# A change to a kernel

A Trainium2 kernel in raw Bass. Each change is traced through the code before it is run; then its result is given, and at the end why.

## The inputs

From the reference program:

~~~python
D_MODEL = 1024
BATCH = 1
SEQ = 1024
DEPTH = 1
DEC_BATCH = 1
DEC_SEQ = 256
PAST_LEN = 128
D_MIX = D_MODEL
HEAD_DIM = 64
D_ATTN = D_MIX // 2
N_HEADS = D_ATTN // HEAD_DIM
N_KV_HEADS = 2
Q_PER_KV = N_HEADS // N_KV_HEADS
D_KV = N_KV_HEADS * HEAD_DIM
D_CONV = D_MIX - D_ATTN
CONV_WIDTH = 31
CONV_PAD = CONV_WIDTH // 2
D_IN = D_ATTN + 2 * D_KV + 2 * D_CONV
N_EXPERTS = 16
CAPACITY_FACTOR = 2
D_EXPERT = D_MODEL
GRID_W = 64
ROPE_THETA = 10000.0
ROPE_AXIS_DIM = HEAD_DIM // 2
Q_BLOCK = 128
EPS = 1e-6
kernel_name = "hybrid_conformer_axialgqa_ec_moe_encoder"
_drawn_inputs = setup_inputs
def setup_inputs(seed: int = 0) -> dict:
    key = jax.random.key(seed)
    ks = jax.random.split(key, 24)
    f32 = jnp.float32
    nrm = lambda k, shape, sc: jax.random.normal(k, shape, f32) * sc
    D = D_MODEL
    return {
        "x_prompt": nrm(ks[0], (BATCH, SEQ, D), 1.0),
        "x_sample": nrm(ks[1], (DEC_BATCH, DEC_SEQ, D), 1.0),
        "c_prompt": nrm(ks[2], (BATCH, D), 1.0),
        "c_sample": nrm(ks[3], (DEC_BATCH, D), 1.0),
        "ada_w": nrm(ks[4], (DEPTH, D, 6 * D), 0.5 * D ** -0.5),
        "ada_b": nrm(ks[5], (DEPTH, 6 * D), 0.02),
        "norm_mix": 1.0 + nrm(ks[6], (DEPTH, D), 0.05),
        "w_in": nrm(ks[7], (DEPTH, D, D_IN), D ** -0.5),
        "q_norm": 1.0 + nrm(ks[8], (DEPTH, HEAD_DIM), 0.05),
        "k_norm": 1.0 + nrm(ks[9], (DEPTH, HEAD_DIM), 0.05),
        "conv_w": nrm(ks[10], (DEPTH, CONV_WIDTH, 1, D_CONV), CONV_WIDTH ** -0.5),
        "conv_b": nrm(ks[11], (DEPTH, D_CONV), 0.02),
        "conv_ln_g": 1.0 + nrm(ks[12], (DEPTH, D_CONV), 0.05),
        "conv_ln_b": nrm(ks[13], (DEPTH, D_CONV), 0.02),
        "w_out": nrm(ks[14], (DEPTH, D_MIX, D), D_MIX ** -0.5),
        "norm_ffn": 1.0 + nrm(ks[15], (DEPTH, D), 0.05),
        "w_router": nrm(ks[16], (DEPTH, D, N_EXPERTS), D ** -0.5),
        "w_gate": nrm(ks[17], (DEPTH, N_EXPERTS, D, D_EXPERT), D ** -0.5),
        "w_up": nrm(ks[18], (DEPTH, N_EXPERTS, D, D_EXPERT), D ** -0.5),
        "w_down": nrm(ks[19], (DEPTH, N_EXPERTS, D_EXPERT, D), D_EXPERT ** -0.5),
    }
def setup_inputs(seed=0):
    import zlib
    import numpy as np
    out = dict(_drawn_inputs(seed))
    spreads = {}
    factors = {'ada_b': 3.94,
     'norm_mix': 6.786,
     'q_norm': 8.0,
     'k_norm': 8.0,
     'conv_b': 8.0,
     'conv_ln_g': 7.046,
     'conv_ln_b': 8.0,
     'norm_ffn': 5.212}
    for name, (base, spread) in spreads.items():
        noise = np.random.default_rng([zlib.crc32(name.encode()), seed]).standard_normal(out[name].shape)
        drawn = base * np.exp(spread * noise) if base else spread * noise
        out[name] = __import__('jax').numpy.asarray(drawn.astype(out[name].dtype))
    for name, factor in factors.items():
        out[name] = (out[name] * factor).astype(out[name].dtype)
    return out
~~~

## The kernel

This version passes the check below. Parts that the changes do not touch are left out, as marked.

~~~python
from contextlib import ExitStack
import numpy as np
import concourse.bass as bass
from concourse import mybir
F32 = mybir.dt.float32
F32R = mybir.dt.float32r
U32 = mybir.dt.uint32
ACT = mybir.ActivationFunctionType
ALU = mybir.AluOpType
AX = mybir.AxisListType
P = 128
D = 1024
KC = D // P
SP_TOK, SS_TOK = 1024, 256
TOK = SP_TOK + SS_TOK
NT = TOK // P
NPAIR = NT // 2
HD = 64
NH = 8
NKV = 2
QPK = NH // NKV
DA = NH * HD
DKV = NKV * HD
DC = D - DA
CC = DC // P
TAPS = 31
PAD = TAPS // 2
D_IN = DA + 2 * DKV + 2 * DC
NQKV = DA + 2 * DKV
NE = 16
CAP_P = 2 * SP_TOK // NE
CAP_S = 2 * SS_TOK // NE
CAP = CAP_P + CAP_S
EPS = 1e-6
LOWEST = -1.0
A_PROMPT = PAD
A_SAMPLE = PAD + SP_TOK + 2 * PAD
A_LEN = A_SAMPLE + SS_TOK + PAD
A_ROW = A_LEN + 4
C_SAMPLE = SP_TOK + 2 * PAD
FIRST = 3 * P
SPANS = ((C_SAMPLE, SS_TOK), (0, FIRST), (FIRST, SP_TOK - FIRST))
PROMPT_TILES = SP_TOK // P
SHIFT1, SCALE1, GATE1, SHIFT2, SCALE2, GATE2 = (i * KC for i in range(6))
ADA_BLOCK = 512
STRIP = 32
ADA_SETS = ((SHIFT1, 4), (GATE1, 4), (SCALE2, 4))
ROW_C, ROW_NMIX, ROW_NFFN, ROW_CB, ROW_LG, ROW_LB, ROW_AB = 0, 16, 24, 32, 36, 40, 44
ROWS = ROW_AB + 48
def encoder_layer(nc, x_p, x_s, c_p, c_s, ada_w, ada_b, norm_mix, w_in, q_norm, k_norm, conv_w, conv_b,
                  ln_g, ln_b, w_out, norm_ffn, w_router, w_gate, w_up, w_down, rope_cos, rope_sin,
                  y_p, y_s):
    xn_p = nc.dram_tensor("xn_prompt", (SP_TOK, D), F32).ap()
    xn_s = nc.dram_tensor("xn_sample", (SS_TOK, D), F32).ap()
# ... lines 55 to 60 left out
    def put(name, shape, dt, offset):
        return nc.alloc_sbuf_tensor_at(name, shape, dt, offset=offset)
    def keep(name, shape, dt=F32):
        n = int(np.prod(shape[1:])) * 4
        t = put(name, shape, dt, at["small"])
        at["small"] += (n + 31) // 32 * 32
        assert at["small"] <= Z1
        return t
# ... lines 69 to 146 left out
    HALF = SP_TOK // 2
    HT = HALF // P
    LOW2 = 32
    RANKED = LOW2 + NE
    FILLED = 2 * LOW2
    JOINT = FILLED + NE
    JOINT_FROM = (CAP_P - CAP_S) // 8
# ... lines 154 to 165 left out
    NPH = 3
    STREAM = NPH * KC
    RING = STREAM // 2
# ... lines 169 to 191 left out
    with ExitStack() as ctx:
        two = [ctx.enter_context(nc.psum_tensor(f"banks{2 * i}", [P, 2, 512], F32)) for i in range(4)]
        def bank(k):
            return two[k // 2][:, k % 2, :]
        def sem(name):
            return ctx.enter_context(nc.semaphore(name))
# ... lines 198 to 318 left out
        hid_hi_ready = sem("hid_hi_ready")
        hid_lo_ready = sem("hid_lo_ready")
        sil_s_ready = sem("sil_s_ready")
        hid_s_ready = sem("hid_s_ready")
# ... lines 323 to 336 left out
        def order(key, uses):
            turn_at[key] = n_turns[0]
            n_turns[0] += uses
# ... lines 340 to 348 left out
        ON_ACT = 2 * NPAIR - 3
        def turn_bank(p, i):
            return (0, 1, 4, 5)[i] if p == 0 else (turn_at["x", p] + i) % 2
        def group(p):
            return 1 if p == NPAIR - 1 else 0
        def pair(p):
            return (p + NPAIR - 1) % NPAIR
        def tile(q):
            return 2 * pair(q // 2) + q % 2
        def x_rows(p):
            src = x_s[0] if group(p) else x_p[0, 2 * P * p:2 * P * (p + 1), :]
            return src.rearrange("(a q) d -> q a d", q=P)
        def a_cols(p):
            return A_SAMPLE if group(p) else A_PROMPT + 2 * P * p
        def attention_phases():
            n = 0
            prompt, sample = (0, SP_TOK // P), (SP_TOK // P, SS_TOK // P)
            for j, (t0, nt) in ((0, prompt), (0, sample), (1, sample), (1, prompt)):
                yield j, t0, nt, n
                n += nt
        phases = list(attention_phases())
        STEPS = sum(ph[2] for ph in phases)
        HEADS_ALL = STEPS * QPK
        steps = [(j, t0 + l, t0, nt, l) for j, t0, nt, _ in phases for l in range(nt)]
        assert len(steps) == STEPS
        def mixed_by(q):
            return (phases[3][3] + q if q < PROMPT_TILES else phases[2][3] + q - PROMPT_TILES) + 1
        STAT_BANK = (((3, 0, SS_TOK),), ((6, 0, FIRST),), ((4, 0, 512), (5, 512, SP_TOK - FIRST)))
        def tile_parts(t_mix, t_c, q):
            s = 0 if q >= PROMPT_TILES else 1 if q < FIRST // P else 2
            o = P * (q - (PROMPT_TILES, 0, FIRST // P)[s])
            return t_mix[:, :, P * q:P * (q + 1)], t_c[s][:, :, o:o + P]
# ... lines 381 to 384 left out
            def ada_cols(s):
                c, n = ADA_SETS[s]
                return slice(P * c, P * c + ADA_BLOCK * n)
# ... lines 388 to 443 left out
            def load_down(e, before=None):
                for i in range(KC // 2):
                    if before is not None:
                        sp.wait_ge(chunk_used, before + 2 * KC + 2 * i + 2)
                    pair = slice(2 * i, 2 * i + 2)
                    sp.dma_start(raw[2][:, pair, :], down_view[e, :, pair, :]).then_inc(raw_loaded[4 + i // 2], 16)
# ... lines 450 to 487 left out
        def _(pool):
# ... lines 489 to 561 left out
            y_s_strips = y_s[0].rearrange("t (j c) -> (t j) c", j=4)
            def expert(e, more):
                if more:
                    pool.wait_ge(xs_turned, e + 1)
                    pool.wait_ge(x_turned, 2 * e + 2)
                    fetch(e + 1, 4 * e + 4)
                pool.tensor_copy(i_now[:, 2:3], i_top_p[:, bass.ds(e, 1)]).then_inc(idx_copied, 1)
                pool.tensor_copy(i_now[:, 3:4], i_row_s[:, bass.ds(e, 1)]).then_inc(idx_copied, 1)
                pool.wait_ge(idx_copied, 4 * e + (6 if more else 4))
                pool.wait_ge(y_s_ready, e + 1)
                pool.sem_inc(pool_steps, 1)
# ... lines 573 to 584 left out
        def _(act):
# ... lines 586 to 639 left out
            def sigmoid(p, i):
                n = CC * p + i
                act.wait_ge(u_ready, n + 1)
                if n >= 2:
                    act.wait_ge(u_gated, n - 1)
                act.activation(sig[:, n % 2, :], bank(2 + n % 2)[:, 256:512], ACT.Sigmoid).then_inc(sig_ready, 1)
# ... lines 646 to 678 left out
            def squares(s):
                for c in range(CC):
                    act.wait_ge(centred, CC * s + c + 1)
                    act.activation(sq_c[s][:, c, :], c_t[s][:, c, :], ACT.Square).then_inc(squared, 1)
            def root(s):
                act.wait_ge(var_ready, s + 1)
                for b, c0, c1 in STAT_BANK[s]:
                    last = act.activation(rt_c[s][:, c0:c1], bank(b)[:, 0:c1 - c0], ACT.Sqrt, scale=1.0 / DC, bias=eps_col[:, :])
                last.then_inc(root_ready, 1)
            def silu_span(s):
                for c in range(CC):
                    act.wait_ge(scaled, CC * s + c + 1)
                    act.activation(c_t[s][:, c, :], c_t[s][:, c, :], ACT.Silu, scale=cols[:, ROW_LG + c:ROW_LG + c + 1],
                                   bias=cols[:, ROW_LB + c:ROW_LB + c + 1]).then_inc(conv_out, 1)
            def gate_row_out(n):
                act.wait_ge(gate_rows_ready, n + 1)
                act.activation(gate1_row[:, n // 2, 512 * (n % 2):512 * (n % 2) + 512], bank(4 + n % 2), ACT.Copy).then_inc(gate_rows_copied, 1)
# ... lines 696 to 706 left out
            def exponent(n, h, nk):
                act.wait_ge(max_ready, n + 1)
                if n >= 2 * QPK:
                    act.wait_ge(sums_inverted, n // QPK - 1)
                act.activation(probs[:, h % 2, 0:P * nk], two[h % 2][:, :, :].rearrange("p b n -> p (b n)")[:, 0:P * nk], ACT.Exp,
                               bias=negmax[:, h:h + 1], accum_out=sums[:, n // QPK % 2, h:h + 1]).then_inc(probs_ready, 1)
# ... lines 713 to 720 left out
            def inv_rows_out(s):
                act.wait_ge(inv_spread, s + 1)
                if s:
                    act.wait_ge(mixed, s)
                act.activation(inv_rows[:, :, :], bank(6 + s % 2)[:, 256:256 + 2 * P].rearrange("p (c q) -> p c q", c=2), ACT.Copy).then_inc(inv_rows_copied, 1)
            def high_weights(k):
                act.wait_ge(w_out_loaded, 16)
                act.wait_ge(scores_ready, HEADS_ALL)
                act.activation(w_hi[:, k, :], w_out_sb[:, k, :], ACT.Copy).then_inc(w_hi_ready, 1)
# ... lines 730 to 769 left out
            def xn_out(q):
                act.wait_ge(x1_recip, q + 1)
                act.activation(xn2[:, q % 2, :], x1[:, q % 2, :], ACT.Copy, scale=rs_x[:, q:q + 1]).then_inc(xn2_late, 1)
# ... lines 773 to 780 left out
            def logits_out(p):
                act.wait_ge(logits_ready, p + 1)
                act.activation(logits_t[:, 2 * P * p:2 * P * (p + 1)], bank(6)[:, 0:2 * P], ACT.Copy).then_inc(logits_copied, 1)
# ... lines 784 to 795 left out
            def exp_logits(g, v):
                act.wait_ge(router_shifted, g + 1)
                act.activation(v, v, ACT.Exp).then_inc(router_exp, 1)
# ... lines 799 to 812 left out
            def split_high(e, c):
                ph, k = c // KC, c % KC
                act.wait_ge(raw_loaded[c // 4], (32 if ph == 2 else 64) * (e + 1))
                act.wait_ge(chunk_used, STREAM * e + c + 1)
                act.activation(high[c % RING][:, :], raw[ph][:, k, :], ACT.Copy).then_inc(hi_ready, 1)
            def silu_strips(e, h):
                act.wait_ge(strips_done, STREAM * e + KC * (h + 1))
                act.activation(sil_s[2 * CAP_S:4 * CAP_S, h, :], bank(6)[0:2 * CAP_S, 256 * h:256 * h + 256], ACT.Silu).then_inc(sil_s_ready, 1)
            def silu_rows(e, h):
                act.wait_ge(chunk_used, RING + STREAM * e + KC * (h + 1))
                act.activation(hid[:, 512 * h:512 * h + 512], bank(2 * h), ACT.Silu).then_inc(sil_ready, 1)
            def hid_high(e, h):
                act.wait_ge(hid_turned, 2 * e + h + 1)
                act.activation(hid_hi[:, 4 * h:4 * h + 4, :], bank(7).rearrange("p (k q) -> p k q", k=4), ACT.Copy).then_inc(hid_hi_ready, 1)
            def strips_hid(e):
                act.wait_ge(hs_turned, e + 1)
                act.activation(hs_t[:, :, :], bank(7)[:, 0:KC * CAP_S].rearrange("p (k q) -> p k q", k=KC), ACT.Copy).then_inc(hs_copied, 1)
            def strips_x(e):
                act.wait_ge(xs_turned, e + 1)
                for k in range(KC):
                    last = act.activation(xs_t[:, k, :], bank(7)[:, CAP_S * k:CAP_S * (k + 1)], ACT.Identity,
                                          scale=a2[:, k, 1:2], bias=mod[:, SHIFT2 + k, 1:2])
                last.then_inc(xs_scaled, 1)
            def x_high(e, h):
                act.wait_ge(x_scaled, 2 * e + h + 1)
                act.activation(x_hi[:, 4 * h:4 * h + 4, :], x_full[:, 4 * h:4 * h + 4, :], ACT.Copy).then_inc(x_hi_ready, 1)
# ... lines 839 to 849 left out
            silu_strips(0, 0)
            def expert(e, more):
                for c in range(8, 14):
                    split_high(e, c)
# ... lines 854 to 863 left out
                split_high(e, 20)
                if more:
                    strips_x(e + 1)
                split_high(e, 21)
# ... lines 868 to 870 left out
                split_high(e, 23)
                if more:
                    x_high(e + 1, 0)
                    x_high(e + 1, 1)
# ... lines 875 to 883 left out
        def _(pe):
# ... lines 885 to 908 left out
            def mod_turn(s, out):
                r = STRIP * ADA_SETS[s][1]
                pe.wait_ge(rows_copied, s + 1)
                for i in range(4):
                    last = pe.transpose(bank(out)[:, P * i:P * i + r], mod_rows[0:r, P * i:P * (i + 1)], ident[0:r, 0:r])
                last.then_inc(rows_turned, 1)
# ... lines 915 to 996 left out
            def turn_last_q():
                for a in range(2):
                    for i in range(3):
                        turn_q(NPAIR - 1, a, i)
                pe.wait_ge(qkv_copied, 2 * NT)
            def mean(s):
                for c in range(CC):
                    pe.wait_ge(conv_done[s], CC * (TAPS - 1) + c + 1)
                    for b, c0, c1 in STAT_BANK[s]:
                        last = pe.matmul(bank(b)[:, 0:c1 - c0], ones[:, :], c_t[s][:, c, c0:c1], start=(c == 0), stop=(c == CC - 1))
                last.then_inc(mean_ready, 1)
            def variance(s):
                pe.wait_ge(squared, CC * (s + 1))
                for c in range(CC):
                    for b, c0, c1 in STAT_BANK[s]:
                        last = pe.matmul(bank(b)[:, 0:c1 - c0], ones[:, :], sq_c[s][:, c, c0:c1], start=(c == 0), stop=(c == CC - 1))
                last.then_inc(var_ready, 1)
            def mod_row(out, row, c, n):
                return pe.matmul(out, ident[:, row:row + 1].to_broadcast([P, out.shape[0]]), mod_rows[:, c:c + n], start=True, stop=True)
            def gate_row(n):
                g, half = n // 2, n % 2
                if n >= 2:
                    pe.wait_ge(gate_rows_copied, n - 1)
                mod_row(bank(4 + n % 2), STRIP * half + g, 0, 512).then_inc(gate_rows_ready, 1)
# ... lines 1021 to 1113 left out
                        last = pe.matmul(two[q % 2][:, half, :], s, w[:, k, 512 * half:512 * half + 512],
                                         start=(k == 0 and i == 0), stop=(k == KC - 1 and i == 2))
                if half == 1 and k1 == KC:
                    last.then_inc(mix_ready, 1)
            def turn_x1(p):
                pe.wait_ge(x1_ready, 2 * p + 2)
                for i in range(4):
                    n = 4 * p + i
                    if n >= 2:
                        pe.wait_ge(t2_free[n % 2], n // 2)
                    for c in range(2):
                        for a in range(2):
                            last = pe.transpose(bank(4 + n % 2)[:, 256 * c + P * a:256 * c + P * (a + 1)],
                                                x1[:, a, P * (2 * i + c):P * (2 * i + c + 1)], ident[:, :])
                    last.then_inc(t2_ready[n % 2], 1)
            def route(p):
                for b in range(2):
                    pe.wait_ge(t2_free[b], 2 * p + 2)
                if p:
                    pe.wait_ge(logits_copied, p)
                scaled_router = router if group(p) else router_p
                for k in range(KC):
                    j = k % 4
                    last = pe.matmul(bank(6)[STRIP * j:STRIP * (j + 1), 0:2 * P], scaled_router[:, k, :], h2_t[:, k, :],
                                     start=(k < 4), stop=(k >= KC - 4))
                last.then_inc(logits_ready, 1)
            def turn_logits(p):
                pe.wait_ge(logits_copied, p + 1)
                for t in range(2 * p, 2 * p + 2):
                    i = 2 * (t % HT) + t // HT if t < 2 * HT else t
                    last = pe.matmul(bank(7)[:, NE * i:NE * (i + 1)], logits_t[:, P * t:P * (t + 1)], pick[:, :], start=True, stop=True)
                return last
            pe.wait_ge(w_lo_ready, KC)
            pe.wait_ge(mixed, STEPS)
            pe.wait_ge(router_loaded, 16)
            pe.wait_ge(pick_made, 3)
            def make_bias():
                pe.wait_ge(router_split, 4)
                for k in range(KC):
                    last = pe.matmul(bank(7)[:, NE * NT:NE * (NT + 2)], ones[:, :], router_b[:, k, :, :].rearrange("p g e -> p (g e)"),
                                     start=(k == 0), stop=(k == KC - 1))
                last.then_inc(bias_made, 1)
            for p in range(NPAIR - 1):
                project_out(2 * p, 0)
                if p:
                    pe.wait_ge(root_ready, 3)
                    turn_x1(p - 1)
                project_out(2 * p, 1)
                if p == 1:
                    make_bias()
                if p:
                    route(p - 1)
                project_out(2 * p + 1, 0)
                if p:
                    turn_logits(p - 1)
                project_out(2 * p + 1, 1)
            project_out(2 * NPAIR - 2, 0, 0, 6)
            turn_x1(NPAIR - 2)
            project_out(2 * NPAIR - 2, 0, 6, KC)
            route(NPAIR - 2)
            project_out(2 * NPAIR - 2, 1, 0, 2)
            turn_logits(NPAIR - 2).then_inc(logits_turned, 1)
            project_out(2 * NPAIR - 2, 1, 2, KC)
            pe.wait_ge(aff_ready, 1)
            pe.wait_ge(padding_made, 1)
            for i in range(HT):
                last = pe.transpose(bank(6)[0:FILLED, P * i:P * (i + 1)], aff_h[:, i, :, :].rearrange("p h e -> p (h e)"), ident[:, :])
            last.then_inc(aff_turned, 1)
            project_out(2 * NPAIR - 1, 0)
            project_out(2 * NPAIR - 1, 1)
            pe.sem_inc(chunk_used, RING)
            pe.wait_ge(mix_gated, NT - 1)
            for h in range(2):
                mod_row(bank(h), STRIP * (2 + h), 0, 512).then_inc(gate2_made, 1)
            turn_x1(NPAIR - 1)
            pe.wait_ge(aff_copied, 1)
            route(NPAIR - 1)
            turn_logits(NPAIR - 1).then_inc(logits_turned, 1)
            pe.wait_ge(mix_gated, NT)
            for j in range(4):
                last = mod_row(bank(3)[STRIP * j:STRIP * (j + 1), 0:256], STRIP * (2 + j // 2) + 1, 256 * (j % 2), 256)
            last.then_inc(gate2_made, 1)
            pe.wait_ge(aff_ready, 2)
            for t in range(SP_TOK // P, NT):
                o = 256 + P * (t - SP_TOK // P)
                last = pe.transpose(bank(7)[0:NE, o:o + P], aff_r[:, t - SP_TOK // P, :], ident[:, :])
            last.then_inc(aff_turned, 1)
            pe.wait_ge(gate2_ready, 3)
            pe.wait_ge(top_float, 2)
            for i in range(2):
                last = pe.transpose(bank(0)[:, NE * i:NE * (i + 1)], top_s4[:, i, :, :].rearrange("e j q -> e (j q)"), ident[0:NE, 0:NE])
            last.then_inc(top_turned, 1)
            pe.wait_ge(top_float, 4)
            for i in range(2):
                last = pe.transpose(bank(1)[:, RANKED * i:RANKED * (i + 1)], top_p[0:RANKED, i, :], ident[0:RANKED, 0:RANKED])
            last.then_inc(top_turned, 1)
            pe.wait_ge(top_copied, 1)
            pe.wait_ge(flip_made, 2)
            pe.matmul(bank(4)[:, 0:2 * NE], flip[:, :], top_sb[:, :, LOW2:RANKED], start=True, stop=True).then_inc(top_flipped, 1)
            def chunk(e, c, s_hi_k, s_lo_k, b):
                ph, k = c // KC, c % KC
                w_high, w_low = high[c % RING], low[ph][:, k, :]
                pe.wait_ge(hi_ready, STREAM * e + c + 1)
                for h in range(2):
                    half = slice(512 * h, 512 * h + 512)
                    pe.matmul(bank(b + h), s_hi_k, w_high[:, half], start=(k == 0), stop=False)
                    pe.matmul(bank(b + h), s_lo_k, w_high[:, half], start=False, stop=False)
                pe.wait_ge(lo_ready, STREAM * e + c + 1)
                for h in range(2):
                    half = slice(512 * h, 512 * h + 512)
                    last = pe.matmul(bank(b + h), s_hi_k, w_low[:, half], start=False, stop=(k == KC - 1))
                last.then_inc(chunk_used, 1)
            def gate_up(e, h, k):
                chunk(e, KC * h + k, x_hi[:, k, :], x_lo[:, k, :], 2 * h)
            def down(e, k):
                chunk(e, 2 * KC + k, hid_hi[:, k, :], hid_lo[:, k, :], 4)
            def strips(e, ph):
                o = 256 if ph == 1 else 0
                for k in range(KC):
                    c = KC * ph + k
                    if ph < 2:
                        s = xs_t[:, k, :]
                    else:
                        s = hs_t[:, 4 * (k // 4) + 2 * (k % 2) + k % 4 // 2, :]
                    if k % 4 == 0:
                        pe.wait_ge(raw_loaded[c // 4], (32 if ph == 2 else 64) * (e + 1))
                    for j in range(4):
                        last = pe.matmul(bank(6)[STRIP * j:STRIP * (j + 1), o:o + 256], s, raw[ph][:, k, 256 * j:256 * j + 256],
                                         start=(k == 0), stop=(k == KC - 1))
                    last.then_inc(strips_done, 1)
            def turn_hid(e, h):
                pe.wait_ge(hid_ready, 2 * e + h + 1)
                for i in range(4):
                    last = pe.transpose(bank(7)[:, P * i:P * (i + 1)], hid[:, P * (4 * h + i):P * (4 * h + i + 1)], ident[:, :])
                last.then_inc(hid_turned, 1)
            def turn_strips(e):
                pe.wait_ge(hid_s_ready, 2 * e + 2)
                pe.wait_ge(hid_lo_ready, 2 * e + 1)
                pe.sem_inc(pe_steps, 1)
                for h in range(2):
                    for i in range(2):
                        n = 2 * h + i
                        last = pe.transpose(bank(7)[:, 2 * CAP_S * n:2 * CAP_S * (n + 1)], hid_s[:, h, P * i:P * (i + 1)],
                                            ident[0:2 * CAP_S, 0:2 * CAP_S])
                last.then_inc(hs_turned, 1)
            def turn_xs(e):
                pe.wait_ge(gathered_s, 16 * e + 16)
                pe.sem_inc(pe_steps, 1)
                for k in range(KC):
                    last = pe.transpose(bank(7)[:, CAP_S * k:CAP_S * (k + 1)], xg_s[:, P * k:P * (k + 1)], ident[0:CAP_S, 0:CAP_S])
                last.then_inc(xs_turned, 1)
            def turn_x_rows(e):
                pe.wait_ge(gathered_p, 16 * e + 16)
                for h in range(2):
                    for i in range(4):
                        k = 4 * h + i
                        last = pe.transpose(bank(h)[:, P * i:P * (i + 1)], xg_p[:, P * k:P * (k + 1)], ident[:, :])
                    last.then_inc(x_turned, 1)
            def expert(e, more):
                pe.wait_ge(x_lo_ready, 2 * e + 2)
                for k in range(4):
                    gate_up(e, 0, k)
                pe.wait_ge(hid_s_ready, 2 * e + 1)
                strips(e, 1)
                for k in range(4, KC):
                    gate_up(e, 0, k)
                gate_up(e, 1, 0)
                gate_up(e, 1, 1)
                turn_hid(e, 0)
                gate_up(e, 1, 2)
                gate_up(e, 1, 3)
                turn_strips(e)
                gate_up(e, 1, 4)
                pe.wait_ge(hs_copied, e + 1)
                strips(e, 2)
                gate_up(e, 1, 5)
                if more:
                    turn_xs(e + 1)
                gate_up(e, 1, 6)
                gate_up(e, 1, 7)
                pe.wait_ge(y_p_ready, e + 1)
                down(e, 0)
                if more:
                    pe.wait_ge(xs_scaled, e + 2)
                down(e, 1)
                turn_hid(e, 1)
                if more:
                    turn_x_rows(e + 1)
                down(e, 2)
                down(e, 3)
                pe.wait_ge(hid_lo_ready, 2 * e + 2)
                if more:
                    pe.wait_ge(y_s_ready, e + 1)
                    strips(e + 1, 0)
                for k in range(4, KC):
                    down(e, k)
            turn_xs(0)
            turn_x_rows(0)
            pe.wait_ge(xs_scaled, 1)
            strips(0, 0)
            with pe.Fori(0, NE - 1) as e:
                expert(e, True)
            expert(NE - 1, False)
        @block.vector
        def _(dve):
            dve.wait_ge(cols_turned, 1)
            dve.tensor_copy(cols[:, :], bank(0)[:, 0:ROWS]).then_inc(cols_ready, 1)
            dve.tensor_copy(taps[:, :, :], bank(0)[:, 128:128 + CC * TAPS].rearrange("p (c t) -> p c t", c=CC)).then_inc(cols_ready, 1)
            def make_tables():
                dve.wait_ge(gains_loaded, 64)
                dve.tensor_scalar(gains[:, 0, :], gains[:, 0, :], HD ** -0.5, None, ALU.mult).then_inc(gains_scaled, 1)
                dve.wait_ge(gains_scaled, 1)
                dve.tensor_scalar(ngains[:, :, :], gains[:, :, :], -1.0, None, ALU.mult).then_inc(gains_scaled, 1)
                dve.wait_ge(gains_scaled, 2)
                for g in range(2):
                    gain = gains[:, g, :].rearrange("p (i b) -> p i b", b=2)
                    ngain = ngains[:, g, :].rearrange("p (i b) -> p i b", b=2)
                    out_c = rope_c[:, :, g, :].rearrange("p t (i b) -> p t i b", b=2)
                    out_s = rope_s[:, :, g, :].rearrange("p t (i b) -> p t i b", b=2)
                    def over_tiles(v):
                        return v.unsqueeze(1).to_broadcast([P, 8, HD // 2])
                    for b in range(2):
                        dve.tensor_tensor(out_c[:, :, :, b], cos_sb[:, :, :], over_tiles(gain[:, :, b]), ALU.mult).then_inc(tables_ready, 1)
                    dve.tensor_tensor(out_s[:, :, :, 0], sin_sb[:, :, :], over_tiles(ngain[:, :, 1]), ALU.mult).then_inc(tables_ready, 1)
                    dve.tensor_tensor(out_s[:, :, :, 1], sin_sb[:, :, :], over_tiles(gain[:, :, 0]), ALU.mult).then_inc(tables_ready, 1)
            def norm_x(p):
                dve.wait_ge(x_root, p + 1)
                dve.reciprocal(rs_x[:, 0:2], rt_x[:, 0:2]).then_inc(x_recip, 1)
                dve.wait_ge(x_recip, p + 1)
                for a in range(2):
                    dve.tensor_scalar(x_in[:, a, :], x_in[:, a, :], rs_x[:, a:a + 1], None, ALU.mult).then_inc(x_normed, 1)
            norm_x(0)
            dve.wait_ge(rows_turned, 1)
            dve.wait_ge(cols_ready, 2)
            def mod_cols(s, turned=7):
                c0, nb = ADA_SETS[s]
                for j in range(nb):
                    c = c0 + 4 * j
                    bias = cols[:, ROW_AB + c:ROW_AB + c + 4].unsqueeze(2).to_broadcast([P, 4, 2])
                    turn = bank(turned).rearrange("p (i r) -> p i r", i=4)[:, :, STRIP * j:STRIP * j + 2]
                    last = dve.tensor_tensor(mod[:, c:c + 4, :], turn, bias, ALU.add)
                last.then_inc(mod_ready, 1)
            mod_cols(0)
            dve.wait_ge(mod_ready, 1)
            def scale_of(out, norm_row, scale_col):
                gain = cols[:, norm_row:norm_row + KC].unsqueeze(2).to_broadcast([P, KC, 2])
                dve.scalar_tensor_tensor(out=out[:, :, :], in0=mod[:, scale_col:scale_col + KC, :], scalar=1.0, in1=gain,
                                         op0=ALU.add, op1=ALU.mult).then_inc(scale_ready, 1)
            scale_of(a1, ROW_NMIX, SCALE1)
            dve.wait_ge(scale_ready, 1)
            def x_out(p, i):
                g = group(pair(p))
                n = turn_at["x", p] + i
                dve.wait_ge(t_ready[n % 2], n // 2 + 1)
                for c in range(2):
                    k = 2 * i + c
                    last = dve.tensor_scalar(h_t[:, (p + 1) % 2, k, :], bank(turn_bank(p, i))[:, 256 * c:256 * (c + 1)], a1[:, k, g:g + 1],
                                             mod[:, SHIFT1 + k, g:g + 1], ALU.mult, ALU.add)
                last.then_inc(t_free[n % 2], 1)
            def low_out(p, a, i):
                t = tile(2 * p + a)
                n = turn_at["q", p, a] + i
                dve.wait_ge(high_ready, 3 * (2 * p + a) + i + 1)
                if i < 2:
                    src = bank(n % 2)[0:HD, :].rearrange("d (h q) -> d h q", h=4)
                    last = dve.tensor_tensor(q_st[HD:P, t, 4 * i:4 * i + 4, :], src,
                                             q_st[0:HD, t, 4 * i:4 * i + 4, :].bitcast(F32), ALU.subtract)
                else:
                    src = bank(n % 2)[0:HD, 0:NKV * P].rearrange("d (j q) -> d j q", j=NKV)
                    for lo in (0, HD):
                        last = dve.tensor_tensor(k_lo[lo:lo + HD, :, P * t:P * (t + 1)], src,
                                                 k_hi[0:HD, :, P * t:P * (t + 1)].bitcast(F32), ALU.subtract)
                last.then_inc(t_free[n % 2], 1)
            def qk_norm(q):
                a = q % 2
                dve.wait_ge(sq_ready, q + 1)
                dve.tensor_reduce(ss_q[:, a, :], sq[:, :, :], AX.X, ALU.add).then_inc(sq_summed, 1)
                dve.wait_ge(q_root, q + 1)
                dve.reciprocal(rs_q[:, a, :], rt_q[:, a, :]).then_inc(q_recip, 1)
                dve.wait_ge(q_recip, q + 1)
                dve.tensor_tensor(qk[a][:, :, :], qk[a][:, :, :], rs_q[:, a, :].unsqueeze(2).to_broadcast([P, 10, HD]),
                                  ALU.mult).then_inc(q_normed, 1)
                dve.wait_ge(q_normed, q + 1)
                for g, h0, nh in ((0, 0, NH), (1, NH, NKV)):
                    tab = rope_c[:, tile(q) % 8, g:g + 1, :].to_broadcast([P, nh, HD])
                    dve.tensor_tensor(rot1[:, h0:h0 + nh, :], qk[a][:, h0:h0 + nh, :], tab, ALU.mult).then_inc(rot1_ready, 1)
                dve.wait_ge(rot1_ready, 2 * q + 2)
                dve.wait_ge(rot2_ready, q + 1)
                dve.tensor_tensor(qk[a][:, :, :], rot1[:, :, :], rot2[:, :, :], ALU.add).then_inc(rotated, 1)
            def gate_u(p, i):
                n = CC * p + i
                dve.wait_ge(sig_ready, n + 1)
                dve.tensor_tensor(a_t[:, i, a_cols(pair(p)):a_cols(pair(p)) + 2 * P], bank(2 + n % 2)[:, 0:256], sig[:, n % 2, :],
                                  ALU.mult).then_inc(u_gated, 1)
            def tap(s, c, k):
                o, n = SPANS[s]
                if isinstance(k, int) and k == 0:
                    dve.tensor_scalar(c_t[s][:, c, :], a_t[:, c, o:o + n], taps[:, c, 0:1], cols[:, ROW_CB + c:ROW_CB + c + 1],
                                      ALU.mult, ALU.add).then_inc(conv_done[s], 1)
                else:
                    dve.wait_ge(conv_done[s], k * CC + (c + 1 - CC))
                    dve.scalar_tensor_tensor(out=c_t[s][:, c, :], in0=a_t[:, c, bass.ds(k + o, n)], scalar=taps[:, c, bass.ds(k, 1)],
                                             in1=c_t[s][:, c, :], op0=ALU.mult, op1=ALU.add).then_inc(conv_done[s], 1)
            def some_taps(s, first, last):
                for i in range(first, last):
                    tap(s, i % CC, i // CC)
            BESIDE = 40
            S_TAPS, A_TAPS = ((0, 0), (0, 70), (70, 124), (124, 124), (124, 124)), ((0, 0), (0, 0), (0, 12), (12, 68), (68, 124))
            def beside(p, first, last):
                if p:
                    todo = [(0, i) for i in range(*S_TAPS[p])] + [(1, i) for i in range(*A_TAPS[p])]
                    n = len(todo)
                    for s, i in todo[n * first // BESIDE:n * last // BESIDE]:
                        tap(s, i % CC, i // CC)
            x_out(0, 1)
            x_out(0, 3)
            for p in range(NPAIR):
                if 0 < p < NPAIR - 1:
                    norm_x(p + 1)
                if p == 1:
                    dve.wait_ge(fills_made, 5)
                gate_u(p, 0)
                beside(p, 0, 4)
                if p:
                    low_out(p - 1, 0, 0)
                    low_out(p - 1, 0, 1)
                beside(p, 4, 6)
                gate_u(p, 1)
                if p:
                    low_out(p - 1, 0, 2)
                beside(p, 6, 10)
                if p:
                    low_out(p - 1, 1, 0)
                    low_out(p - 1, 1, 1)
                beside(p, 10, 12)
                gate_u(p, 2)
                if p:
                    low_out(p - 1, 1, 2)
                beside(p, 12, 16)
                if p == 0:
                    norm_x(1)
                if p + 1 < NPAIR:
                    x_out(p + 1, 1)
                beside(p, 16, 20)
                gate_u(p, 3)
                if p + 1 < NPAIR:
                    x_out(p + 1, 3)
                beside(p, 20, 35)
                if p == 0:
                    make_tables()
                qk_norm(2 * p)
                beside(p, 35, BESIDE)
                qk_norm(2 * p + 1)
            for a in range(2):
                for i in range(3):
                    low_out(NPAIR - 1, a, i)
            def centre(s):
                dve.wait_ge(mean_ready, s + 1)
                for c in range(CC):
                    for b, c0, c1 in STAT_BANK[s]:
                        last = dve.scalar_tensor_tensor(out=c_t[s][:, c, c0:c1], in0=bank(b)[:, 0:c1 - c0], scalar=-1.0 / DC,
                                                        in1=c_t[s][:, c, c0:c1], op0=ALU.mult, op1=ALU.add)
                    last.then_inc(centred, 1)
            def scale_span(s):
                dve.wait_ge(root_ready, s + 1)
                dve.reciprocal(rs_c[s][:, :], rt_c[s][:, :]).then_inc(inv_ready, 1)
                dve.wait_ge(inv_ready, s + 1)
                dve.wait_ge(squared, CC * (s + 1))
                for c in range(CC):
                    dve.tensor_tensor(c_t[s][:, c, :], c_t[s][:, c, :], rs_c[s][:, :], ALU.mult).then_inc(scaled, 1)
# ... lines 1484 to 1487 left out
            AHEAD = 5
# ... lines 1489 to 1496 left out
            def maximum(n, h, nk):
                dve.wait_ge(scores_ready, n + 1)
                dve.tensor_reduce(negmax[:, h:h + 1], two[h % 2][:, :, :].rearrange("p b n -> p (b n)")[:, 0:P * nk], AX.X,
                                  ALU.max, negate=True).then_inc(max_ready, 1)
            def low_weights(k):
                dve.wait_ge(w_hi_ready, k + 1)
                dve.tensor_tensor(w_lo[:, k, :], w_out_sb[:, k, :], w_hi[:, k, :].bitcast(F32), ALU.subtract).then_inc(w_lo_ready, 1)
            def tile_low(q):
                dve.wait_ge(s_hi_ready, q + 1)
                attn, conv = tile_parts(mix_t, c_t, q)
                attn_lo, conv_lo = tile_parts(mix_lo, c_lo, q)
                dve.tensor_tensor(attn_lo, attn, s_hi[:, q % 2, 0:CC, :].bitcast(F32), ALU.subtract)
                dve.tensor_tensor(conv_lo, conv, s_hi[:, q % 2, CC:KC, :].bitcast(F32), ALU.subtract).then_inc(s_lo_ready, 1)
            def invert(s):
                dve.wait_ge(probs_ready, QPK * (s + 1))
                if s >= 2:
                    dve.wait_ge(inv_spread, s - 1)
                dve.reciprocal(inv[:, s % 2, :], sums[:, s % 2, :]).then_inc(sums_inverted, 1)
# ... lines 1515 to 1520 left out
            def maximum_of(n):
                if n < HEADS_ALL:
                    maximum(n, n % QPK, steps[n // QPK][3])
            LATE = CC * (TAPS - AHEAD)
            PROMPT_STEPS = NKV * PROMPT_TILES
# ... lines 1526 to 1533 left out
                def step_taps(m):
                    if t0 == 0:
                        first, last = (LATE * (3 * (PROMPT_TILES * j + l) + i) // (3 * PROMPT_STEPS) for i in (m, m + 1))
                        some_taps(2, CC * AHEAD + first, CC * AHEAD + last)
# ... lines 1538 to 1568 left out
            def recip_x1(q):
                dve.wait_ge(x1_root, q + 1)
                dve.reciprocal(rs_x[:, q:q + 1], rt_x[:, q:q + 1]).then_inc(x1_recip, 1)
            def norm_x1(q):
                recip_x1(q)
                dve.wait_ge(x1_recip, q + 1)
                dve.tensor_scalar(xn2[:, q % 2, :], x1[:, q % 2, :], rs_x[:, q:q + 1], None, ALU.mult).then_inc(xn2_ready, 1)
# ... lines 1576 to 1579 left out
                    dve.tensor_tensor(router_b[:, :, g, :], router[:, :, 0:NE], shift.to_broadcast([P, KC, NE]), ALU.mult).then_inc(router_split, 1)
                dve.tensor_tensor(router_p[:, :, :], router[:, :, :], a2[:, :, 0:1].to_broadcast([P, KC, STRIP]), ALU.mult).then_inc(router_split, 1)
                dve.wait_ge(router_split, 3)
                dve.tensor_tensor(router[:, :, :], router[:, :, :], a2[:, :, 1:2].to_broadcast([P, KC, STRIP]), ALU.mult).then_inc(router_split, 1)
            def h2_out(p):
                if p:
                    dve.wait_ge(logits_ready, p)
                for i in range(1, 4, 2):
                    n = 4 * p + i
                    dve.wait_ge(t2_ready[n % 2], n // 2 + 1)
                    dve.tensor_copy(h2_t[:, 2 * i:2 * i + 2, :], bank(4 + n % 2).rearrange("p (c q) -> p c q", c=2)).then_inc(t2_free[n % 2], 1)
            scale_span(2)
            dve.wait_ge(gate_rows_copied, 4)
            dve.wait_ge(scale_ready, 2)
            gate_mix(0)
            tile_low(2)
            split_router()
            norm_x1(0)
            for p in range(NPAIR - 1):
                gate_mix(2 * p + 1)
                tile_low(2 * p + 3)
                h2_out(p)
                if p < NPAIR - 2:
                    norm_x1(2 * p + 1)
                    gate_mix(2 * p + 2)
                    tile_low(2 * p + 4)
                    norm_x1(2 * p + 2)
            recip_x1(2 * NPAIR - 3)
            def shift_logits(g, lg, v, m, rs):
                bias = bank(7)[:, NE * (NT + g):NE * (NT + g + 1)]
                for _ in v.shape[1:-1]:
                    bias = bias.unsqueeze(1)
                dve.wait_ge(logits_turned, g + 1)
                dve.wait_ge(x1_recip, (2 * NPAIR - 2, 2 * NPAIR)[g])
                dve.tensor_tensor(v, lg, rs.unsqueeze(len(rs.shape)).to_broadcast(list(v.shape)), ALU.mult).then_inc(router_logits, 1)
                dve.wait_ge(bias_made, 1)
                dve.wait_ge(router_logits, 3 * g + 1)
                dve.tensor_tensor(v, v, bias.to_broadcast(list(v.shape)), ALU.add).then_inc(router_logits, 1)
                dve.wait_ge(router_logits, 3 * g + 2)
                dve.tensor_reduce(m, v, AX.X, ALU.max).then_inc(router_logits, 1)
                dve.wait_ge(router_logits, 3 * g + 3)
                dve.tensor_tensor(v, v, m.unsqueeze(len(m.shape)).to_broadcast(list(v.shape)), ALU.subtract).then_inc(router_shifted, 1)
            def affinities(g, v, m, inv):
                dve.wait_ge(router_exp, g + 1)
                dve.tensor_reduce(m, v, AX.X, ALU.add).then_inc(router_sum, 1)
                dve.wait_ge(router_sum, g + 1)
                dve.reciprocal(inv, m).then_inc(router_inv, 1)
                dve.wait_ge(router_inv, g + 1)
                dve.tensor_tensor(v, v, inv.unsqueeze(len(inv.shape)).to_broadcast(list(v.shape)), ALU.mult).then_inc(aff_ready, 1)
            def top_eight(r):
                n = JOINT if r >= JOINT_FROM else RANKED
                eight = top_p[0:n, 0, 8 * r:8 * r + 8]
                if r:
                    dve.wait_ge(top_p_step, 3 * r)
                dve.max(eight, aff_p[0:n, :]).then_inc(top_p_step, 1)
                dve.wait_ge(top_p_step, 3 * r + 1)
                dve.max_index(idx_p[0:n, 8 * r:8 * r + 8], eight, aff_p[0:n, :]).then_inc(top_p_step, 1)
                if r < CAP_P // 8 - 1:
                    dve.wait_ge(top_p_step, 3 * r + 2)
                    dve.match_replace(aff_p[0:n, :], eight, aff_p[0:n, :], LOWEST).then_inc(top_p_step, 1)
            TP = SP_TOK // P
            prompt_rows = [smx[:, i, 0:TP].rearrange("p (s h) -> p s h", h=2) for i in range(3)]
            sample_rows = [smx[:, i, TP:NT] for i in range(3)]
            prompt_aff, sample_aff = aff_h[:, :, 0:3:2, :], aff_r[:, :, :]
            shift_logits(0, bank(7)[:, 0:NE * TP].rearrange("p (s h e) -> p s h e", h=2, e=NE), prompt_aff, prompt_rows[0],
                         rs_x[:, 0:TP].rearrange("p (h s) -> p s h", h=2))
            affinities(0, prompt_aff, prompt_rows[1], prompt_rows[2])
            dve.wait_ge(aff_turned, 1)
            dve.tensor_copy(aff_p[0:FILLED, :], bank(6)[0:FILLED, :]).then_inc(aff_copied, 1)
            dve.wait_ge(aff_copied, 1)
            for r in range(CAP_P // 8):
                if r == JOINT_FROM:
                    dve.wait_ge(padding_made, 2)
                    dve.wait_ge(aff_copied, 2)
                top_eight(r)
                if r == 0:
                    gate_mix(2 * NPAIR - 2)
                if r == 4:
                    recip_x1(2 * NPAIR - 2)
                if r == 5:
                    gate_mix(2 * NPAIR - 1)
                if r == 9:
                    recip_x1(2 * NPAIR - 1)
                    shift_logits(1, bank(7)[:, NE * TP:NE * NT].rearrange("p (t e) -> p t e", e=NE), sample_aff, sample_rows[0],
                                 rs_x[:, TP:NT])
                if r == 10:
                    affinities(1, sample_aff, sample_rows[1], sample_rows[2])
                if r == 11:
                    dve.wait_ge(aff_turned, 2)
                    dve.tensor_copy(aff_p[FILLED:JOINT, 0:SS_TOK], bank(7)[0:NE, 256:256 + SS_TOK]).then_inc(aff_copied, 1)
            dve.wait_ge(top_p_step, 3 * (CAP_P // 8) - 1)
            top_s = top_p[FILLED:JOINT, 0, CAP_P - CAP_S:CAP_P]
            idx_s = idx_p[FILLED:JOINT, CAP_P - CAP_S:CAP_P]
            dve.tensor_copy(top_s4[:, 0, :, :], top_s.unsqueeze(1).to_broadcast([NE, 4, CAP_S])).then_inc(top_float, 1)
            dve.tensor_copy(top_s4[:, 1, :, :], idx_s.unsqueeze(1).to_broadcast([NE, 4, CAP_S])).then_inc(top_float, 1)
            dve.tensor_copy(top_p[0:RANKED, 1, :], idx_p[0:RANKED, :]).then_inc(top_float, 2)
            dve.wait_ge(top_turned, 1)
            dve.tensor_copy(g_top_s[:, 0:NE], bank(0)[:, 0:NE]).then_inc(top_ready, 1)
            dve.wait_ge(strip_no_made, 4)
            dve.tensor_scalar(i_row_s[:, :], bank(0)[:, NE:2 * NE], 4.0, strip_no[:, 0:1], ALU.mult, ALU.add).then_inc(top_ready, 1)
            dve.tensor_copy(i_top_s[0:CAP_S, 0:NE], bank(0)[0:CAP_S, NE:2 * NE]).then_inc(top_ready, 1)
            dve.wait_ge(top_turned, 2)
            dve.tensor_copy(top_sb[:, :, :], bank(1)[:, 0:2 * RANKED].rearrange("p (i e) -> p i e", i=2)).then_inc(top_copied, 1)
            dve.wait_ge(top_copied, 1)
            dve.wait_ge(top_flipped, 1)
            second = bank(4)[:, 0:2 * NE].rearrange("p (i e) -> p i e", i=2)
            dve.tensor_tensor(from_low[:, :], top_sb[:, 0, 0:NE], second[:, 0, :], ALU.is_ge).then_inc(idx_chosen, 1)
            dve.scalar_tensor_tensor(out=idx_step[:, :], in0=top_sb[:, 1, 0:NE], scalar=float(-HALF), in1=second[:, 1, :],
                                     op0=ALU.add, op1=ALU.subtract).then_inc(idx_chosen, 1)
            dve.tensor_tensor(g_top_p[:, 0:NE], top_sb[:, 0, 0:NE], second[:, 0, :], ALU.max).then_inc(top_ready, 1)
            dve.wait_ge(idx_chosen, 2)
            dve.tensor_tensor(idx_step[:, :], idx_step[:, :], from_low[:, :], ALU.mult).then_inc(idx_chosen, 1)
            dve.wait_ge(idx_chosen, 3)
            dve.scalar_tensor_tensor(out=i_top_p[:, 0:NE], in0=second[:, 1, :], scalar=float(HALF), in1=idx_step[:, :],
                                     op0=ALU.add, op1=ALU.add).then_inc(top_ready, 1)
            def split_low(e, c):
                ph, k = c // KC, c % KC
                dve.wait_ge(hi_ready, STREAM * e + c + 1)
                dve.wait_ge(strips_done, STREAM * e + c + 1)
                dve.tensor_tensor(low[ph][:, k, :], raw[ph][:, k, :], high[c % RING][:, :].bitcast(F32), ALU.subtract).then_inc(lo_ready, 1)
            def x_scale(e):
                for h in range(2):
                    dve.wait_ge(x_turned, 2 * e + h + 1)
                    for i in range(4):
                        k = 4 * h + i
                        last = dve.tensor_scalar(x_full[:, k, :], bank(h)[:, P * i:P * (i + 1)], a2[:, k, 0:1], mod[:, SHIFT2 + k, 0:1],
                                                 ALU.mult, ALU.add)
                    last.then_inc(x_scaled, 1)
            def x_low(e):
                for h in range(2):
                    dve.wait_ge(x_hi_ready, 2 * e + h + 1)
                    rows = slice(4 * h, 4 * h + 4)
                    dve.tensor_tensor(x_lo[:, rows, :], x_full[:, rows, :], x_hi[:, rows, :].bitcast(F32), ALU.subtract).then_inc(x_lo_ready, 1)
            def up_strips(e, h):
                dve.wait_ge(sil_s_ready, 2 * e + h + 1)
                dve.tensor_tensor(hid_s[:, h, :], sil_s[2 * CAP_S:4 * CAP_S, h, :], bank(6)[2 * CAP_S:4 * CAP_S, 256 * h:256 * h + 256],
                                  ALU.mult).then_inc(hid_s_ready, 1)
            def up_rows(e, h):
                dve.wait_ge(sil_ready, 2 * e + h + 1)
                half = slice(512 * h, 512 * h + 512)
                dve.tensor_tensor(hid[:, half], hid[:, half], bank(2 * h + 1), ALU.mult).then_inc(hid_ready, 1)
            def hid_low(e, h):
                dve.wait_ge(hid_hi_ready, 2 * e + h + 1)
                rows = slice(4 * h, 4 * h + 4)
                dve.tensor_tensor(hid_lo[:, rows, :], bank(7).rearrange("p (k q) -> p k q", k=4), hid_hi[:, rows, :].bitcast(F32),
                                  ALU.subtract).then_inc(hid_lo_ready, 1)
            def y_strips(e):
                dve.wait_ge(ye_free, e + 1)
                dve.wait_ge(strips_done, STREAM * e + STREAM)
                dve.scalar_tensor_tensor(out=ye_s[:, :], in0=bank(6)[:, 0:256], scalar=g_top_s[:, bass.ds(e, 1)], in1=gate2_s[:, :],
                                         op0=ALU.mult, op1=ALU.mult).then_inc(y_s_ready, 1)
            def y_rows(e):
                dve.wait_ge(chunk_used, RING + STREAM * e + STREAM)
                for h in range(2):
                    half = slice(512 * h, 512 * h + 512)
                    last = dve.scalar_tensor_tensor(out=ye_p[:, half], in0=bank(4 + h), scalar=g_top_p[:, bass.ds(e, 1)],
                                                    in1=gate2_p[:, half], op0=ALU.mult, op1=ALU.mult)
                last.then_inc(y_p_ready, 1)
            def expert(e, more):
                for c in range(4, KC):
                    split_low(e, c)
                up_strips(e, 1)
                split_low(e, 8)
                split_low(e, 9)
                up_rows(e, 0)
                split_low(e, 10)
                split_low(e, 11)
                hid_low(e, 0)
                for c in range(12, 16):
                    split_low(e, c)
                y_strips(e)
                split_low(e, 16)
                split_low(e, 17)
                up_rows(e, 1)
                split_low(e, 18)
                hid_low(e, 1)
                split_low(e, 19)
                if more:
                    x_scale(e + 1)
                    x_low(e + 1)
                for c in range(20, 24):
                    split_low(e, c)
                if more:
                    up_strips(e + 1, 0)
                    for c in range(4):
                        split_low(e + 1, c)
                y_rows(e)
            dve.sem_inc(y_p_ready, 1)
            dve.wait_ge(gate2_ready, 3)
            x_scale(0)
            x_low(0)
            up_strips(0, 0)
            for c in range(4):
                split_low(0, c)
            with dve.Fori(0, NE - 1) as e:
                expert(e, True)
            expert(NE - 1, False)
def rope_tables():
    pos = np.arange(SP_TOK)
    inv = (10000.0 ** (-np.arange(0, HD // 2, 2, dtype=np.float32) / np.float32(HD // 2))).astype(np.float32)
    row = (pos // 64).astype(np.float32)
    col = (pos % 64).astype(np.float32)
    ang = np.concatenate([row[:, None] * inv, col[:, None] * inv], axis=-1)
    return np.cos(ang).astype(np.float32), np.sin(ang).astype(np.float32)
_INS = ["x_prompt", "x_sample", "c_prompt", "c_sample", "ada_w", "ada_b", "norm_mix", "w_in", "q_norm", "k_norm",
        "conv_w", "conv_b", "conv_ln_g", "conv_ln_b", "w_out", "norm_ffn", "w_router", "w_gate", "w_up", "w_down"]
def kernel(**inputs):
    import concourse.bacc as bacc
    from concourse.bass_utils import run_bass_kernel_spmd
    nc = bacc.Bacc("TRN2", target_bir_lowering=False, num_devices=1)
    arrays, args = {}, []
    for name in _INS:
        arrays[f"in_{name}"] = np.ascontiguousarray(inputs[name])
    arrays["in_rope_cos"], arrays["in_rope_sin"] = rope_tables()
    for name, a in arrays.items():
        args.append(nc.dram_tensor(name, a.shape, mybir.dt.from_np(a.dtype), kind="ExternalInput").ap())
    for name, shape in (("out_prompt", (1, SP_TOK, D)), ("out_sample", (1, SS_TOK, D))):
        args.append(nc.dram_tensor(name, shape, F32, kind="ExternalOutput").ap())
    encoder_layer(nc, *args)
    r = run_bass_kernel_spmd(nc, [arrays], core_ids=[0])
    return r.results[0]["out_prompt"], r.results[0]["out_sample"]
~~~

## The check

Each version is built for the chip and then run in the instruction-level simulator with its race detector on. The run must end, and the outputs must be finite and agree with the reference within bounds. A version can fail by a data race, a semaphore race, a deadlock, NaN or inf, wrong values, a read of memory that it has not written, or a refusal by the build. The simulator fills memory that was never written with NaN and refuses most reads of bytes that still belong to an earlier tile.

## Change 1, to the kernel above

~~~diff
--- before.py
+++ after.py
@@ -1286,9 +1286,9 @@
                 gate_up(e, 1, 4)
                 pe.wait_ge(hs_copied, e + 1)
                 strips(e, 2)
-                gate_up(e, 1, 5)
                 if more:
                     turn_xs(e + 1)
+                gate_up(e, 1, 5)
                 gate_up(e, 1, 6)
                 gate_up(e, 1, 7)
                 pe.wait_ge(y_p_ready, e + 1)
@@ -1296,15 +1296,14 @@
                 if more:
                     pe.wait_ge(xs_scaled, e + 2)
                 down(e, 1)
+                down(e, 2)
+                down(e, 3)
                 turn_hid(e, 1)
                 if more:
                     turn_x_rows(e + 1)
-                down(e, 2)
-                down(e, 3)
-                pe.wait_ge(hid_lo_ready, 2 * e + 2)
-                if more:
                     pe.wait_ge(y_s_ready, e + 1)
                     strips(e + 1, 0)
+                pe.wait_ge(hid_lo_ready, 2 * e + 2)
                 for k in range(4, KC):
                     down(e, k)
             turn_xs(0)
~~~

### Trace

1. The diff by hunks.
 - Hunk 1: `turn_xs(e + 1)` moves ahead of `gate_up(e, 1, 5)` (chunk 13). It touches `gathered_s`, `xg_s`, bank 7, `pe_steps` and `xs_turned`.
 - Hunk 2a: `down(e, 2)` and `down(e, 3)` (chunks 18 and 19) move ahead of `turn_hid(e, 1)` and `turn_x_rows(e + 1)`. They touch banks 4 and 5, `hi_ready`, `lo_ready`, `chunk_used`; the passed calls touch bank 7, `hid_turned`, banks 0 and 1, `x_turned`.
 - Hunk 2b: the `hid_lo_ready` wait moves behind `y_s_ready` and `strips(e + 1, 0)`, which touches bank 6 and `strips_done`.

2. Hunk 1, bank 7. Does the earlier `turn_xs` overwrite bytes still being read? Bank 7 last held the output of `turn_strips(e)`, read by ACT in `strips_hid`, which increments `hs_copied`. PE passes `pe.wait_ge(hs_copied, e + 1)` before `strips(e, 2)`, so that read is finished. The hidden-row contents before it were closed by `pe.wait_ge(hid_lo_ready, 2 * e + 1)` inside `turn_strips`. No bank 7 conflict arises.

3. Hunk 1, progress. For e=0, `turn_xs(1)` waits `gathered_s` at 32. The Pool's `expert(0)` issues `fetch(1, 4)` after `xs_turned` reaches 1 and `x_turned` reaches 2, both supplied by the prologue calls `turn_xs(0)` and `turn_x_rows(0)`. The body of `fetch` is left out; nothing printed makes it depend on chunk 13. `strips_x(1)` then rewrites `xs_t`, whose last readers are the matmuls of `strips(0, 1)`. These precede the transposes on PE, matmuls complete in program order, and ACT waits `xs_turned`. That also closes.

4. Hunk 2a, operands. Do `down(e, 2)` and `down(e, 3)` read halves of `hid_hi` and `hid_lo` not yet made? They read slices 2 and 3, written by `hid_high(e, 0)` and `hid_low(e, 0)`. The wait for `hid_lo_ready` at 2e+1 precedes them, so the data exists.

5. Hunk 2a, waits of `chunk`. For e=0, `down(0, 2)` waits `hi_ready` at 19 and `lo_ready` at 19. `down(0, 3)` waits `hi_ready` at 20, issues its high products, then waits `lo_ready` at 20. The only producer is `split_low`, one increment per call: the prologue gives 4 (chunks 0 to 3), then `expert(0)` gives chunks 4 to 7, 8 and 9, 10 and 11, 12 to 15, 16 and 17, and 18, in that order. After chunk 18 the count is 19. So `down(0, 2)` can pass, and `down(0, 3)` needs the call for chunk 19.

6. What precedes that call on DVE? The lines are `split_low(e, 18)`, `hid_low(e, 1)`, `split_low(e, 19)`. `hid_low(0, 1)` starts with `dve.wait_ge(hid_hi_ready, 2 * e + h + 1)`, which is 2. `hid_hi_ready` rises only in ACT's `hid_high`, and its second increment comes from `hid_high(0, 1)`, which waits `hid_turned` at 2. `hid_turned` rises once per `turn_hid`: `turn_hid(0, 0)` gives 1 and `turn_hid(0, 1)` would give 2.

7. Where is `turn_hid(0, 1)` now? It stands after `down(e, 3)` on PE. PE's queue is held at `lo_ready` 20, with the count at 19. The Trainium skill's "TensorE: Matmul & The Clock Gate" allows only weight loads to be pulled ahead; matmuls, hence these transposes, stay in order, and an unmet wait in front of them is not passed. Could another increment bring `lo_ready` to 20? Every printed increment is in `split_low`, all on DVE, and DVE itself is waiting. The cycle is PE (`lo_ready` 20), DVE (`hid_hi_ready` 2), ACT (`hid_turned` 2), PE.

8. Would the old order have closed it? There `turn_hid(0, 1)` followed `down(e, 1)`, needing only `lo_ready` 18, so DVE was released before chunk 19 was required. The change removes exactly that release. Some ACT placements are left out, but no ACT placement can produce `hid_turned` 2.

9. Hunk 2b. `strips(e + 1, 0)` writes bank 6 after `y_s_ready` at e+1, still waited first, which covers DVE's read in `y_strips`. It loses the order after `hid_lo_ready`, yet `hid_lo` and bank 6 are separate. `down(e, 4)` still follows the moved wait. This place adds no fault.

10. Weighing. No race precedes the stop in the printed lines: bank 7 is closed by `hs_copied`, and the early down chunks read finished halves. The circular wait of steps 5 to 7 depends on no timing and occurs in the first expert at chunk 19. The forecast is that PE, DVE and ACT wait on each other forever.

Verdict before the run: it deadlocks (chance of passing: 2 in 100).

### Result

The version deadlocked.

~~~text
DeadlockException: Deadlock detected!
simulate(): machine quiescent with 35 timeline(s) still parked — deadlock:
  core 0 I-2050: parked on SemWait { wait: SyncWait { sync_type: semaphore, id: 237, ant_name: Some("hid_turned"), wait_mode: sem_ge_reg, wait_value: None, wait_reg: Some("Activation_tmp_2047") }, receive_overhead_ns: 8 }
  core 0 I-426: parked on SemWait { wait: SyncWait { sync_type: semaphore, id: 233, ant_name: Some("chunk_used"), wait_mode: sem_ge_reg, wait_value: None, wait_reg: Some("SP_tmp_423") }, receive_overhead_ns: 0 }
  core 0 I-6169: parked on SemWait { wait: SyncWait { sync_type: semaphore, id: 232, ant_name: Some("lo_ready"), wait_mode: sem_ge_reg, wait_value: None, wait_reg: Some("PE_tmp_6161") }, receive_overhead_ns: 29 }
~~~

## Trying a fix

Steps 5 to 7 found this. `I-6169` is PE parked on `lo_ready`, and `I-2050` is ACT parked on `hid_turned`. The excerpt prints three of 35 parked timelines and omits DVE's. `turn_hid(e, 1)` must precede `down(e, 3)`; directly behind `down(e, 1)` it also precedes `down(e, 2)`.

~~~diff
--- before.py
+++ after.py
@@ -1297,7 +1297,7 @@
                     pe.wait_ge(xs_scaled, e + 2)
                 down(e, 1)
+                turn_hid(e, 1)
                 down(e, 2)
                 down(e, 3)
-                turn_hid(e, 1)
                 if more:
                     turn_x_rows(e + 1)
~~~

`turn_hid(e, 1)` needs only `up_rows(e, 1)`, which stands before `split_low(e, 18)`, so ACT and DVE are released before chunk 19. Its bank 7 write still follows `xs_scaled`. `turn_x_rows(e + 1)` stays late, but `split_low(e, 19)` precedes `x_scale(e + 1)`, so no new cycle shows. The early `turn_xs` and `strips` remain; their risk lies in the left-out `fetch` and load waits, and looks small. Chance of passing: 91 in 100.

The patched version passed the check.

The run confirms that releasing `hid_low(e, 1)` before chunk 19 ends the stop; the patched version was not run on a chip. The patch cures the fault but gives up both chunks' place ahead of `turn_hid(e, 1)`. The try's "must precede `down(e, 3)`" holds for the printed DVE order. Moving `split_low(e, 19)` ahead of `hid_low(e, 1)` would open the ring at another place. The load waits it weighed rest on left-out lines.

## Why change 1 failed

The deciding rule is from the code: each engine's stream is in order, and three streams whose waits form a ring never move again. What protected these lines before the change was the place of `turn_hid(e, 1)` ahead of `down(e, 3)`. A chip would hang too: the Trainium skill's "Debugging Trainium Hangs" names an unsatisfiable set of semaphore waits as a cause.

The trace in hindsight. The forecast was right, and steps 5 to 7 decided it. The result's lines show the semaphores that PE and ACT wait on, without the values; the values and the DVE link come from the code. Step 3 rested on the left-out body of `fetch`. The left-out ACT placements of step 8 could have shortened the ring to PE and ACT through `hi_ready`, but could not have opened it; PE's printed wait on `lo_ready` fits the ring of step 7. The patched version keeps the early `turn_xs(e + 1)`, both `down` chunks ahead of `turn_x_rows(e + 1)`, and `strips(e + 1, 0)` ahead of the `hid_lo_ready` wait. Its run bears out steps 2, 3 and 9 together, for the simulator only; no run tested one of these moves alone.

To carry over. When a consumer's chunks on one engine are moved ahead of the transpose that another engine's stream waits for, count how many producer increments that stream gives before its own wait, and compare the count with the highest value the moved chunks need.
